# A change to a kernel

A Trainium2 kernel in Tile. Each change is traced through the code before it is run; then its result is given, and at the end why.

## The inputs

From the reference program:

~~~python
D_MODEL = 1024
BATCH = 1
SEQ = 1024
DEPTH = 2
GRID_W = 64
CTX_LEN = 256
HEAD_DIM = 64
BRANCH_W = D_MODEL // 2
MIX_W = 2 * BRANCH_W
NA_HEADS = BRANCH_W // HEAD_DIM
NA_WIN_ROWS = 8
NA_WIN_COLS = 16
GQA_HEADS = BRANCH_W // HEAD_DIM
GQA_KV_HEADS = 2
GQA_GROUP = GQA_HEADS // GQA_KV_HEADS
GQA_KV_W = GQA_KV_HEADS * HEAD_DIM
ROPE_THETA = 10000.0
ROPE_FREQS = HEAD_DIM // 4
Q_BLOCK = 128
RWKV_HEADS = BRANCH_W // HEAD_DIM
DECAY_LORA = 32
ICLR_LORA = 32
HY_WIDTH = BRANCH_W
HY_ORDER = 2
HY_POS_BANDS = 16
HY_POS_DIM = 1 + 2 * HY_POS_BANDS
HY_FILTER_HIDDEN = 64
HY_DECAY_TARGET = 1e-2
HY_FAST_DECAY_PCT = 0.3
HY_SLOW_DECAY_PCT = 1.5
NORM_EPS = 1e-6
RWKV_GN_EPS = 64e-5
N_ATTN_LAYERS = (DEPTH + 1) // 2
N_REC_LAYERS = DEPTH // 2
ATTN_SPLITS = (BRANCH_W, BRANCH_W, BRANCH_W, BRANCH_W, BRANCH_W, GQA_KV_W, GQA_KV_W, BRANCH_W)
ATTN_IN = 6 * BRANCH_W + 2 * GQA_KV_W
RWKV_SHIFT_W = 3 * BRANCH_W + 2 * DECAY_LORA + 2 * ICLR_LORA
~~~

The reference program's inputs, by name, type and shape:

~~~text
x: float32 [1, 1024, 1024]
c: float32 [1, 1024]
ctx: float32 [1, 256, 1024]
c_ctx: float32 [1024]
attn_norm: float32 [1, 1024]
attn_ada_w: float32 [1, 1024, 3072]
attn_ada_b: float32 [1, 3072]
attn_w_in: float32 [1, 1024, 3328]
na_rpb: float32 [1, 8, 15, 31]
gqa_q_gain: float32 [1, 64]
gqa_k_gain: float32 [1, 64]
attn_w_out: float32 [1, 1024, 1024]
rec_norm: float32 [1, 1024]
rec_ada_w: float32 [1, 1024, 3072]
rec_ada_b: float32 [1, 3072]
rec_w_in: float32 [1, 1024, 4224]
rwkv_mu: float32 [1, 1664]
rwkv_w0: float32 [1, 2, 512]
rwkv_w_up: float32 [1, 2, 32, 512]
rwkv_a0: float32 [1, 2, 512]
rwkv_a_up: float32 [1, 2, 32, 512]
rwkv_k_k: float32 [1, 512]
rwkv_k_a: float32 [1, 512]
rwkv_r_k: float32 [1, 8, 64]
rwkv_gn_w: float32 [1, 512]
rwkv_gn_b: float32 [1, 512]
hy_short: float32 [1, 3, 1536]
hy_w1: float32 [1, 33, 64]
hy_b1: float32 [1, 64]
hy_w2: float32 [1, 64, 64]
hy_b2: float32 [1, 64]
hy_w3: float32 [1, 64, 2048]
hy_b3: float32 [1, 2048]
hy_skip: float32 [1, 2, 512]
rec_w_out: float32 [1, 1024, 1024]
final_norm: float32 [1024]
~~~

## The kernel

This version passes the check below. Parts that the changes do not touch are left out, as marked.

~~~python
import math
from contextlib import ExitStack
from itertools import chain
import numpy as np
import concourse.bass as bass
import concourse.tile as tile
from concourse import mybir
F32 = mybir.dt.float32
F32R = mybir.dt.float32r
AF = mybir.ActivationFunctionType
ALU = mybir.AluOpType
AX = mybir.AxisListType
PSUM = bass.MemoryType.PSUM
DRAM = bass.MemoryType.DRAM
D = 1024
NL = 1024
NC_ = 256
NT = NL + NC_
KT = D // 128
BIG = 1.0e30
CHUNKS = [(0, 256), (256, 512), (768, 512)]
def constants():
# ... lines 23 to 36 left out
    cs, sn = np.cos(ang.astype(np.float64)), np.sin(ang.astype(np.float64))
# ... lines 38 to 42 left out
    for ty in range(2):
        for g in range(4):
            c0 = (0, 8, 24, 32)[g]
# ... lines 46 to 93 left out
    win = np.exp(-tn[:, None] * np.abs(dl)).astype(f32)
    order = (4 * np.arange(256).reshape(2, 1, 128) + np.arange(4).reshape(1, 4, 1)).reshape(-1)
    c["k_feats"] = np.ascontiguousarray(feats[order].T)
    c["k_win"] = win[order].reshape(8, 128, 512)
    c["k_ident2"] = np.concatenate([np.eye(64), np.eye(64)], 0).astype(np.float32)
    return c
COL0 = (0, 8, 24, 32)
STG, STP = 5, 4
FB = 2
PB = (1, 1, 1, 1, 1)
HPACE = [(2,1),(3,1),(4,0),(5,0),(8,1),(9,1),(6,2),(7,2),(10,1),(11,1),(12,1),(13,1),(14,0),(15,0)]
FG = (2, 1, 1, 1)
PACE = (5,3,3,3)
NX = 3
XA = 0
A4, B3 = (4, 5, 6, 7), (0, 1, 2)
PLAN = {b: [(b - 29, A4, False)] for b in range(29, 37)}
PLAN[35].append((0, B3, False))
PLAN[36].append((1, B3, False))
PLAN[37] = [(t, (0, 1, 2, 3), True) for t in (6, 7)]
PLAN[38] = [(t, (0, 1, 2, 3), True) for t in (4, 5)]
# ... lines 115 to 123 stand in the diff
    def evac(self, out, in_, w=(1, 1)):
        self.rr += 1
        if self.rr % (w[0] + w[1]) < w[0]:
            self.nc.vector.tensor_copy(out=out, in_=in_)
        else:
            self.nc.scalar.copy(out=out, in_=in_)
    def split(self, hi, lo, full, hi_eng="s", lo_eng="p"):
        nc = self.nc
        if hi_eng == "s":
            nc.scalar.copy(out=hi, in_=full)
        else:
            nc.vector.tensor_copy(out=hi, in_=full)
        e = nc.gpsimd if lo_eng == "p" else nc.vector
        e.tensor_tensor(out=lo, in0=full, in1=hi.bitcast(F32), op=ALU.subtract)
    def run(self):
        nc, tc, a = self.nc, self.tc, self.a
        with ExitStack() as st:
            self.dram = st.enter_context(tc.tile_pool(name="dram", bufs=1, space=DRAM))
            self.cp = st.enter_context(tc.tile_pool(name="const", bufs=1, reuse_waits="tile"))
            self.ident = self.cp.tile([128, 128], F32, name="ident")
            nc.sync.dma_start(out=self.ident, in_=a["k_ident"])
            self.eps = self.cp.tile([128, 1], F32, name="eps")
            nc.vector.memset(self.eps, 1e-6)
            with ExitStack() as l0:
                self.lp = l0.enter_context(tc.tile_pool(name="const0", bufs=1, reuse_waits="tile"))
# ... lines 149 to 152 left out
    def dt(self, shape, name, dt=F32):
        return self.dram.tile(shape, dt, name=name, tag=name)
# ... lines 155 to 161 left out
        ps = pp.tile([128, 512], F32, name="ps_cond", tag="t", bufs=3)
# ... lines 163 to 169 left out
    def ada_columns(self, w_ap, b_ap, g_ap, wp, wq, pp):
# ... lines 171 to 174 left out
        pt = pp.tile([128, 512], F32, name="ps_ac", tag="t", bufs=3)
# ... lines 176 to 180 left out
        def load(g):
            for kind in range(2):
# ... lines 183 to 188 left out
                c0 = kind * D + g * 256
# ... lines 190 to 194 left out
        for g in range(4):
# ... lines 196 to 198 left out
            for kind in range(2):
                for k in range(KT):
                    c0 = k % 4 * 32
                    nc.tensor.matmul(ps[c0:c0 + 32, kind * 256:kind * 256 + 256], self.condT[:, k, :], ws[g, kind][:, k, :],
                                     start=(k < 4), stop=(k >= 4), tile_position=(0, c0))
            rows = wp.tile([128, 512], F32, name="ac_rows", tag="ac_rows", bufs=1)
            self.evac(rows, ps)
            ps = pp.tile([128, 2, 2, 2], F32, name="ps_ac", tag="t", bufs=3)
            for kind in range(2):
                for f in range(2):
                    c0 = kind * 256 + f * 128
# ... lines 210 to 216 left out
    def norm_t(self, xt, tt, xT, wp, pp):
# ... lines 218 to 221 left out
        rs = wp.tile([128, 1], F32, name="nm_rs", tag="nm_rs", bufs=4)
        nc.scalar.activation(out=ss, in_=ss, func=AF.Sqrt, bias=self.eps, scale=1.0 / D)
        nc.vector.reciprocal(out=rs, in_=ss)
# ... lines 225 to 238 left out
        for k, ci, t0, n in cuts:
# ... lines 240 to 244 left out
        for k, ci, t0, n in cuts:
# ... lines 246 to 248 left out
    def norm_mod(self, xt, tt, mods, x, wp, pp):
        nc = self.nc
        ci = 1 if tt < 2 else 0
# ... lines 252 to 256 left out
        rs = wp.tile([128, 1], F32, name="nm_rs", tag="nm_rs", bufs=4)
        nc.vector.reciprocal(out=rs, in_=sd)
# ... lines 259 to 275 left out
    def wload(self):
        nc = self.nc
        w_ap, blocks, wp, raws, _ = self.wq
        if blocks:
            c0, n = blocks.pop(0)
            nk = w_ap.shape[0] // 128
# ... lines 282 to 284 left out
    def wsplit(self):
        w_ap, _, wp, raws, ready = self.wq
        if raws:
            raw, n = raws.pop(0)
            nk = w_ap.shape[0] // 128
# ... lines 290 to 299 left out
    def mm3(self, ps, ahi, alo, bhi, blo, nk=KT):
# ... lines 301 to 306 left out
    def gemm_fm(self, w, sub, x, pp, chunks=CHUNKS):
        hi, lo = w
        s = slice(sub * 128, (sub + 1) * 128)
        for t0, n in chunks:
# ... lines 311 to 316 left out
        ps = pp.tile([128, 512], F32, name="g_ps", tag="g", bufs=3)
# ... lines 318 to 320 left out
    def ada_later(self, jobs, wp, pp):
# ... lines 322 to 324 left out
        last = None
# ... lines 326 to 334 left out
        for w_ap, b_ap, blk, conds, dst in jobs:
            cs = slice(blk * 512, blk * 512 + 512)
# ... lines 337 to 348 left out
            last = acc, cs, b_ap, dst
        finish(*last)
    def layer0(self):
        nc, tc, a = self.nc, self.tc, self.a
        dt = self.dt
        self.G0 = dt([1024, NT], "G0")
        self.QS = {x: [dt([128, NT], f"q{x}{h}") for h in range(8)] for x in "ab"}
        self.KS = {"a": [dt([2, 64, NT], f"ka{h}") for h in range(8)],
                   "b": [dt([2, 64, NT], f"kb{h}") for h in range(2)]}
        self.VA = dt([NT, 512], "VA")
        self.VB = dt([NT, 128], "VB")
        self.M0 = dt([1024, NT], "M0")
        self.X1 = dt([NT, D], "X1")
        self.AD = [dt([2, 3072], f"AD{i}") for i in range(2)]
        with ExitStack() as st:
            xp = st.enter_context(tc.tile_pool(name="l0x", bufs=1, reuse_waits="tile"))
            xhi = xp.tile([128, KT, NT], F32R, name="xhi")
            xlo = []
            wq = st.enter_context(tc.tile_pool(name="g1w", bufs=1, reuse_waits="tile"))
            with ExitStack() as s3:
                wp = s3.enter_context(tc.tile_pool(name="adap", bufs=1, reuse_waits="tile"))
                pp = s3.enter_context(tc.tile_pool(name="adaps", bufs=2, space=PSUM, reuse_waits="tile"))
# ... lines 371 to 395 left out
    def gemm1(self, x, wp):
        nc, tc, a = self.nc, self.tc, self.a
        xa = lambda p, k, t0, n: x[1][k // 2][:, k % 2, t0:t0 + n] if p else x[0][:, k, t0:t0 + n]
        with ExitStack() as st:
            sp = st.enter_context(tc.tile_pool(name="g1s", bufs=1, reuse_waits="tile"))
            pp = st.enter_context(tc.tile_pool(name="g1p", bufs=2, space=PSUM, reuse_waits="tile"))
            gst = ExitStack()
            gp = gst.enter_context(tc.tile_pool(name="g1g", bufs=1, side="right", reuse_waits="tile"))
# ... lines 404 to 412 left out
            for nm, src, f in (("q", "gqa_q_gain", -0.125), ("k", "gqa_k_gain", 1.0)):
# ... lines 414 to 416 left out
                gain[nm] = sp.tile([128, 1], F32, name=f"gain{nm}")
# ... lines 418 to 438 left out
            def normed(w, sub, g, put, dst, b):
                hi = sp.tile([128, NT], F32R, name="hst", tag="hst", bufs=2)
                lo = sp.tile([128, NT], F32R, name="lst", tag="lst", bufs=2)
                for t0, n, ps in self.gemm_fm(w, sub, xa, pp):
# ... lines 443 to 449 left out
                    ri = sq
# ... lines 451 to 463 left out
            def plain(blk, f, put, dst):
                w = self.wnext()
                for sub in range(2):
                    hi = sp.tile([128, NT], F32R, name="hst", tag="hst", bufs=2)
                    lo = sp.tile([128, NT], F32R, name="lst", tag="lst", bufs=2)
                    for t0, n, ps in self.gemm_fm(w, sub, xa, pp):
# ... lines 470 to 477 left out
                        for h, l, src in views:
                            nc.scalar.activation(out=h, in_=src, func=AF.Copy, scale=f)
                            nc.vector.scalar_tensor_tensor(out=l, in0=src, scalar=f, in1=h.bitcast(F32),
                                                           op0=ALU.mult, op1=ALU.subtract)
                    put(dst, hi, lo, (blk % 2) * 2 + sub)
                    step(STP)
            fill = chain(self.bias_tables(),
# ... lines 485 to 487 left out
            def step(n):
                for _ in range(n):
                    next(fill, None)
            gates(11, 512)
            w = self.wnext()
            vf = sp.tile([128, NT], F32, name="vf", tag="gst", bufs=2)
            for t0, n, ps in self.gemm_fm(w, 1, xa, pp):
                self.evac(vf[:, t0:t0 + n], ps)
            vt = sp.tile([128, 10, 128], F32, name="vt", tag="gst", bufs=2)
            for t4 in range(0, 10, 4):
                m = min(4, 10 - t4)
                p3 = pp.tile([128, 4, 128], F32, name="v_t", tag="n", bufs=2)
                for q in range(m):
                    nc.tensor.transpose(p3[:, q, :], vf[:, (t4 + q) * 128:(t4 + q + 1) * 128], self.ident)
                nc.vector.tensor_copy(out=vt[:, t4:t4 + m, :], in_=p3[:, 0:m, :])
            nc.scalar.dma_start(out=self.VB.rearrange("(t p) f -> p t f", p=128), in_=vt)
            normed(w, 0, "k", to_k, self.KS["b"], 0)
            for i, blk in enumerate((8, 9)):
                gates((12, 6)[i], (768, 0)[i])
                w = self.wnext()
                for sub in range(2):
                    normed(w, sub, "q", to_q, self.QS["b"], i * 2 + sub)
            self.vectors(gp, pp)
            gst.close()
# ... lines 512 to 518 stand in the diff
                for tt in range(10):
                    ps = self.gemm_tm(w, 256, x, tt, pp)
                    vo = sp.tile([128, 256], F32, name="vo", tag="vo", bufs=3)
                    self.evac(vo, ps)
                    step(tt % 2)
                    nc.scalar.dma_start(out=self.VA[tt * 128:(tt + 1) * 128, i * 256:(i + 1) * 256], in_=vo)
            for blk in (2, 3):
                plain(blk, 1.0, to_k, self.KS["a"])
            for blk in (0, 1):
# ... lines 528 to 625 stand in the diff
        for g in range(4):
            for qc in range(16):
                off = COL0[g] - 16 * g - qc + 15 + 16
                with self.tc.issue_after(self.last_load.ins):
# ... lines 630 to 728 stand in the diff
            for z in (slice(0, 512), slice(512, 1024)):
                self.split(whi[:, k, z], wlo[:, k, z], raw[:, z])
        self.wo = whi, wlo
        self.m_pool = self.wo_stack.enter_context(self.tc.tile_pool(name="m_even", bufs=1, side="right", reuse_waits="tile"))
    def context_rows(self, pp):
        nc = self.nc
        whi, wlo = self.wo
        p = self.m_pool
        gate = p.tile([128, D], F32, name="mod2", tag="mod2", bufs=1)
        nc.sync.dma_start(out=gate, in_=self.AD[0][1, 2 * D:3 * D].partition_broadcast(128))
        self.xctx = []
        for tt in range(2):
            mh, ml = self.load_m(tt, p)
            xt = p.tile([128, D], F32, name=f"x_c{tt}")
            nc.sync.dma_start(out=xt, in_=self.xsrc(tt))
            self.xctx.append(xt)
            for h in range(2):
                cs = slice(h * 512, h * 512 + 512)
                ps = pp.tile([128, 512], F32, name="c_ps", tag="h")
                n = 0
                for x, w in ((mh, whi), (mh, wlo), (ml, whi)):
                    for k in range(KT):
                        nc.tensor.matmul(ps, x[:, k, :], w[:, k, cs], start=(n == 0), stop=(n == 23))
                        n += 1
                        if n % 6 == 0:
                            yield
                nc.vector.tensor_tensor(out=ps, in0=ps, in1=gate[:, cs], op=ALU.mult)
                nc.vector.tensor_tensor(out=xt[:, cs], in0=xt[:, cs], in1=ps, op=ALU.add)
    def load_m(self, tt, wp):
        nc = self.nc
        m = wp.tile([128, KT, 128], F32, name="m0", tag="xt", bufs=1)
# ... lines 760 to 764 left out
    def gemm2(self, x, wp, pp):
        nc, a = self.nc, self.a
        whi, wlo = self.wo
        for ci, tiles in ((1, range(2)), (0, range(2, 10))):
# ... lines 769 to 775 left out
            for tt in tiles:
# ... lines 777 to 779 left out
                else:
# ... lines 781 to 783 left out
                    for h in range(2):
                        cs = slice(h * 512, h * 512 + 512)
# ... lines 786 to 794 left out
    def layer1(self):
# ... lines 796 to 807 left out
        with ExitStack():
            with ExitStack() as s2:
                xp = s2.enter_context(tc.tile_pool(name="l1x", bufs=1, reuse_waits="tile"))
                xl = [xp.tile([128, KT, NL], F32R, name=f"xl{p}") for p in range(2)]
                cst = ExitStack()
                xp = cst.enter_context(tc.tile_pool(name="l1c", bufs=1, reuse_waits="tile"))
# ... lines 814 to 816 left out
                with ExitStack() as s3:
                    wp = s3.enter_context(tc.tile_pool(name="adap1", bufs=1, reuse_waits="tile"))
                    pp = s3.enter_context(tc.tile_pool(name="adaps1", bufs=2, space=PSUM, reuse_waits="tile"))
# ... lines 820 to 839 left out
        ps = pp.tile([128, 512], F32, name="ps_vec", tag="n", bufs=2)
# ... lines 841 to 845 left out
    def gemm3(self, x):
        nc, tc, a = self.nc, self.tc, self.a
        w_in = a["rec_w_in"]
        LAT = CHUNKS[1:]
        with ExitStack() as st:
            pp = st.enter_context(tc.tile_pool(name="g3p", bufs=2, space=PSUM, reuse_waits="tile"))
            wp = st.enter_context(tc.tile_pool(name="g3w", bufs=1, reuse_waits="tile"))
            hm = self.cp.tile([128, 13], F32, name="hm")
            om = self.cp.tile([128, 13], F32, name="om")
            m0 = self.vofs["rwkv_mu"]
# ... lines 856 to 873 left out
            fill = iter(())
# ... lines 875 to 910 left out
            def conv(w, b, g=None, zdst=None):
                _, ul = padded(w, 0, LAT)
# ... lines 913 to 924 left out
                fs = slice(q * 128, (q + 1) * 128)
# ... lines 926 to 958 left out
            sp = sh.enter_context(tc.tile_pool(name="g3s", bufs=1, reuse_waits="tile"))
            hst = ExitStack()
            hp = hst.enter_context(tc.tile_pool(name="hyw", bufs=1, side="right", reuse_waits="tile"))
            hpp = hst.enter_context(tc.tile_pool(name="hyp", bufs=1, side="right", space=PSUM, reuse_waits="tile"))
# ... lines 963 to 967 left out
            fill = self.hyena(hp, hpp, z)
# ... lines 969 to 982 left out
            rp = rst.enter_context(tc.tile_pool(name="g3r", bufs=1, side="right", reuse_waits="tile"))
            s1 = ExitStack()
            xp = s1.enter_context(tc.tile_pool(name="l1c2", bufs=1, reuse_waits="tile"))
# ... lines 986 to 988 left out
            sp = s1.enter_context(tc.tile_pool(name="g3s1", bufs=1, reuse_waits="tile"))
            mp = s1.enter_context(tc.tile_pool(name="g3m", bufs=1, space=PSUM, reuse_waits="tile"))
# ... lines 991 to 994 left out
            fill = self.rw_gates(rp, mp)
# ... lines 996 to 1007 left out
            sp = st.enter_context(tc.tile_pool(name="g3s2", bufs=1, reuse_waits="tile"))
# ... lines 1009 to 1014 left out
    def rw_init(self):
        nc, tc, a = self.nc, self.tc, self.a
        self.fst = ExitStack()
        self.ep = self.fst.enter_context(tc.tile_pool(name="rwe", bufs=5, side="right", reuse_waits="tile"))
        self.fpst = ExitStack()
        fp = self.fp = self.fpst.enter_context(tc.tile_pool(name="rwf", bufs=2, side="right", reuse_waits="tile"))
        self.pst = ExitStack()
        self.rpa = self.pst.enter_context(tc.tile_pool(name="rwpa", bufs=1, side="right", space=PSUM, reuse_waits="tile"))
# ... lines 1023 to 1025 left out
        C = self.C = {}
# ... lines 1027 to 1065 left out
    def rw_keys(self, j, o, sp, pp):
        nc = self.nc
        kk = sp.tile([128, NT], F32, name="kk", tag="kk", bufs=2)
        for t0, n in CHUNKS:
# ... lines 1070 to 1079 left out
        rows = slice(j * 128, j * 128 + 128)
# ... lines 1081 to 1130 left out
    def rwkv(self):
        nc, tc, a = self.nc, self.tc, self.a
        with ExitStack() as st:
            kp = st.enter_context(tc.tile_pool(name="rwk", bufs=1, reuse_waits="tile"))
            pp = st.enter_context(tc.tile_pool(name="rwp", bufs=1, space=PSUM, reuse_waits="tile"))
            wp = st.enter_context(tc.tile_pool(name="rww", bufs=2, reuse_waits="tile"))
# ... lines 1137 to 1144 left out
            C["LO"].append([kp.tile([128, 4, 128], F32, name=f"LO1{i}") for i in range(5)])
# ... lines 1146 to 1206 left out
        return (self.rpa if tag in "fs" else self.rpb).tile(shape, F32, name=name, tag=tag, bufs=bufs)
# ... lines 1208 to 1214 left out
    def rw_front(self, F, q, wp, bufs):
# ... lines 1216 to 1220 left out
        rows = slice(j * 128, j * 128 + 128)
# ... lines 1222 to 1235 left out
        ps = self.rps([128, 2, 256], "cs_ps", *tags[0])
# ... lines 1237 to 1250 left out
        kv, kf = v3(kk[:, 0]), v3(kk[:, 1])
# ... lines 1252 to 1272 left out
        mask = C["gm"][:, d, :]
        W = 128 if lat else 64
        for h in range(2):
# ... lines 1276 to 1289 left out
            for c in range(2):
                s0, t0 = (0, 32) if d == 0 else (32, 0)
# ... lines 1292 to 1298 left out
        ps = self.rps([128, 4, 128], "bk_ps", *tags[2])
        for ci in range(4):
# ... lines 1301 to 1304 left out
        ps = self.rps([128, 4, 128], "rh_ps", *tags[3])
# ... lines 1306 to 1341 left out
    def rw_solve(self, F, q, n):
# ... lines 1343 to 1346 left out
        rows = slice(F["j"] * 128, F["j"] * 128 + 128)
# ... lines 1348 to 1355 left out
        ps = prod(xt, R, "y_ps")
        Z = wp.tile([128, 4, 128], F32, name="Z", bufs=1)
        nc.scalar.copy(out=Z, in_=ps)
        ps = prod(LO, Z, "z_ps")
        nc.vector.tensor_tensor(out=R, in0=R, in1=ps, op=ALU.subtract)
        ps = prod(xt, R, "w_ps")
# ... lines 1362 to 1367 left out
    def rw_trans(self, F, q):
# ... lines 1369 to 1374 left out
        ps = self.rps([128, 2, 512], "ph_ps", "p", PB[1])[:, :, 0:256].rearrange("p c (k i t) -> p c k i t", k=2, i=2)
        for i in range(2):
            for h in range(2):
                zo = slice(64 * h, 64 * h + 64)
                for k in ((1, 0) if lat else (1,)):
                    for c in range(2):
                        z = slice(64 * c, 64 * c + 64)
                        rhs = BT[z, 2 * i + c, zo] if k else gm[z, h, 2 * i + c, :]
                        nc.tensor.matmul(ps[zo, c, k, i, :], At[z, 2 * h + i, :], rhs, start=True, stop=True,
                                         tile_position=(64 * c, 64 * h))
# ... lines 1385 to 1388 left out
    def rw_scan(self, F, q, Y):
# ... lines 1390 to 1398 left out
        for ci in (range(4) if d == 0 else range(3, -1, -1)):
# ... lines 1400 to 1410 left out
            if lat:
# ... lines 1412 to 1417 left out
                for h, zo in heads:
                    nc.tensor.matmul(yp[zc, i, zo], gm[:, h, ci, :], UV[:, i, c, h, :], start=False, stop=(h == 1),
                                     tile_position=(0, 64 * c))
# ... lines 1421 to 1426 left out
    def rw_bonus(self, j, q):
        nc, C, wp = self.nc, self.C, self.wp
        rows, tok = slice(j * 128, j * 128 + 128), slice(q * 256, q * 256 + 256)
# ... lines 1430 to 1442 left out
        ps = self.rps([128, 256], "bo_ps", "r", PB[4])
# ... lines 1444 to 1446 left out
    def rw_readout(self, j, q, Y, vg):
# ... lines 1448 to 1462 left out
        rs = wp.tile([128, 4], F32, name="grs")
# ... lines 1464 to 1470 left out
        ps = self.rps([128, 2, 128], "yt_ps", "r", PB[4])
# ... lines 1472 to 1482 left out
        m = [wp.tile([128, 256], F32R, name="m1", tag="m1", bufs=3) for _ in range(2)]
# ... lines 1484 to 1498 left out
    def dft(self, mats, kc, zc, zs, wp, pp, out, W=512, done=None):
# ... lines 1500 to 1533 left out
    def hyena_hidden(self, pp):
        nc, tc, a = self.nc, self.tc, self.a
        self.h2 = self.lp.tile([65, NL], F32, name="hh2")
        with ExitStack() as st:
            kp = st.enter_context(tc.tile_pool(name="hkh", bufs=1, side="right", reuse_waits="tile"))
# ... lines 1539 to 1557 left out
    def hyena_kernels(self, pp):
# ... lines 1559 to 1561 left out
        with ExitStack() as st:
            kp = st.enter_context(tc.tile_pool(name="hkk", bufs=1, side="right", reuse_waits="tile"))
# ... lines 1564 to 1587 left out
                        win = wp.tile([128, W], F32, name="win", tag="hwin", bufs=2)
# ... lines 1589 to 1616 left out
                                hs[0] = wp.tile([128, 2, W], F32, name="hs", tag="hs", bufs=2)
# ... lines 1618 to 1662 left out
                    hs = wp.tile([128, 2, W], F32, name="hs", tag="hs" + t, bufs=2)
# ... lines 1664 to 1716 left out
class Final:
    def __init__(self, k, st):
        self.k, self.nc, self.tc, self.a = k, k.nc, k.tc, k.a
        self.p = st.enter_context(self.tc.tile_pool(name="fw", bufs=1, side="right", reuse_waits="tile"))
        self.ssq = k.ep.tile([128, 8, 2], F32, name="fssq", bufs=1)
        self.w, self.x2, self.nm = {}, {}, 0
        k.m3 = {}
        self.cs = [slice(512 * h, 512 * h + 512) for h in range(2)]
    def take(self, pool, tag, dt=F32R, shape=(128, 512)):
        return pool.tile(list(shape), dt, name="f" + tag, tag=tag,
                         bufs=1 if tag in "LX" else 5 if pool is self.k.ep else 7)
# ... lines 1728 to 1772 left out
        rs = self.k.ep.tile([128, 1], F32, name="frs", tag="frs", bufs=3)
# ... lines 1774 to 1782 left out
    def after(self, b):
        nc, k, take = self.nc, self.k, self.take
        ep, wp = k.ep, k.wp
        four = lambda f: [[f(i, h) for h in range(2)] for i in range(2)]
        if b == 28:
            self.raws = [take(wp, "gm", F32) for _ in range(2)]
            self.gate1 = [take(ep, t, F32) for t in ("AKR", "BT")]
            for h in range(2):
                nc.sync.dma_start(out=self.gate1[h], in_=k.AD[1][0, 2 * D + 512 * h:2 * D + 512 * h + 512].partition_broadcast(128))
            self.fm = [take(ep, t) for t in ("R", "gm")]
            for n in range(4, 8):
                self.weights(n, four(lambda i, h: self.p.tile([128, 512], F32R, name=f"fw{n}{i}{h}")))
        if 28 < b < 36:
            self.resid(b - 29, [take(wp, t, F32) for t in ("AKR", "BT")])
        if b == 31:
            self.fm += [take(wp, "R") for _ in range(4)]
        if b == 33:
            lx = [take(ep, t, F32R, (128, D)) for t in "LX"]
            self.weights(0, four(lambda i, h: take(ep, "LO0")))
            self.weights(1, [[t[:, z] for z in self.cs] for t in lx])
        if b == 34:
            self.weights(2, four(lambda i, h: take(wp, "gm")))
            self.weights(3, [[take(wp, "gm"), take(wp, "R")], [take(wp, "R"), take(ep, "LO0")]])
        if b == 36:
            self.resid(7, [take(ep, t, F32) for t in ("AKR", "BT")])
            k.m3[4] = take(ep, "R", F32R, (128, 2, 256))
        if b == 37:
            for q, t in ((3, "R"), (2, "AKR"), (1, "BT")):
                k.m3[q] = take(ep, t, F32R, (128, 2, 256))
            self.fn = [take(ep, t, F32) for t in ("R", "gm")]
            for h in range(2):
                nc.sync.dma_start(out=self.fn[h], in_=self.a["final_norm"][self.cs[h]].partition_broadcast(128))
        for t, ks, last in PLAN.get(b, ()):
            self.project(t, ks, last)
# ... lines 1817 to 1822 left out
        elif n not in ("c", "c_ctx", "final_norm", "gqa_q_gain", "gqa_k_gain"):
# ... lines 1824 to 1843 left out
~~~

## The check

Each version is built for the chip and then run in the instruction-level simulator with its race detector on. The run must end, and the outputs must be finite and agree with the reference within bounds. A version can fail by a data race, a semaphore race, a deadlock, NaN or inf, wrong values, a read of memory that it has not written, or a refusal by the build. The simulator fills memory that was never written with NaN and refuses most reads of bytes that still belong to an earlier tile. Tile gives a tile its slot at its first write; tiles of one tag take their slots in the order in which the code first writes them, while other ready work may be reordered; a deadlock over slots is found when the kernel is built.

## Change 1, to the kernel above

~~~diff
--- before.py
+++ after.py
@@ -115,9 +115,25 @@
 PLAN[39] = [(t, (0, 1, 2, 3), True) for t in (2, 3)]
 PLAN[40] = [(t, (3,), True) for t in (0, 1)]
 INVS = (0,2,5)
+class Ordered:
+    def __init__(self, nc, tc):
+        self.pe, self.tc, self.on = nc.tensor, tc, False
+    def keep(self, ins):
+        if self.on:
+            self.tc.keep_in_program_order(ins)
+        return ins
+    def matmul(self, *args, **kw):
+        return self.keep(self.pe.matmul(*args, **kw))
+    def transpose(self, *args, **kw):
+        return self.keep(self.pe.transpose(*args, **kw))
+class Core:
+    def __init__(self, nc, tc):
+        self.nc, self.tensor = nc, Ordered(nc, tc)
+    def __getattr__(self, name):
+        return getattr(self.nc, name)
 class K:
     def __init__(self, nc, tc, a, stop=None):
-        self.nc, self.tc, self.a = nc, tc, a
+        self.nc, self.tc, self.a = Core(nc, tc), tc, a
         self.stop = stop
         self.wo = None
         self.rr = 0
@@ -512,7 +528,8 @@
             self.hyena_hidden(pp)
             self.qk0 = ExitStack()
             p = self.qk0.enter_context(tc.tile_pool(name="qk0", bufs=1, side="right", reuse_waits="tile"))
-            self.first = self.load_k(p, self.KS["b"][0], 2), [self.load_q(p, self.QS["b"][hh], 2) for hh in range(2)]
+            self.first = (self.load_k(p, self.KS["b"][0], 1),
+                          [[self.load_q(p, self.QS["b"][hh], t0, n, f"q{n}", 2) for hh in range(2)] for t0, n in CHUNKS[:2]])
             gates(7, 256)
             for i, blk in enumerate((4, 5)):
                 w = self.wnext()
@@ -528,98 +545,145 @@
                 plain(blk, -0.125, to_q, self.QS["a"])
             for _ in fill:
                 pass
-    def load_q(self, pool, qs, bufs=4):
-        q = pool.tile([128, NT], F32R, name="q", tag="q", bufs=bufs)
-        self.nc.sync.dma_start(out=q.bitcast(F32), in_=qs)
+    def load_q(self, pool, qs, t0, n, tag="q", bufs=6):
+        q = pool.tile([128, 2, n], F32R, name="q", tag=tag, bufs=bufs)
+        for part in range(2):
+            for h in range(2):
+                self.nc.sync.dma_start(out=q[64 * h:64 * h + 64, part].bitcast(F32), in_=qs[64 * part:64 * part + 64, t0:t0 + n])
         return q
     def load_k(self, pool, ks, bufs=4):
-        nc = self.nc
-        k = []
+        k = pool.tile([128, NT], F32R, name="k", tag="k", bufs=bufs)
+        self.nc.sync.dma_start(out=k.bitcast(F32), in_=ks.rearrange("a d t -> (a d) t"))
+        return k
+    def qk(self, ps, q, k):
         for part in range(2):
-            t = pool.tile([128, NT], F32R, name="k", tag="k", bufs=bufs)
-            for h in range(2):
-                nc.sync.dma_start(out=t[64 * h:64 * h + 64, :].bitcast(F32), in_=ks[part])
-            k.append(t)
-        return k
-    def qk(self, ps, q, k, ks):
-        self.nc.tensor.matmul(ps, q, k[0][ks], start=True, stop=False)
-        self.nc.tensor.matmul(ps, q, k[1][ks], start=False, stop=True)
-    def probs_t(self, p, nch, pool, pp):
-        nc = self.nc
-        pt = pool.tile([128, nch, 128], F32, name="pt", tag="pt", bufs=3)
-        for c4 in range(0, nch, 4):
-            m = min(4, nch - c4)
-            ps = pp.tile([128, 4, 128], F32, name="pt_ps", tag="t", bufs=2)
-            for c in range(m):
-                nc.tensor.transpose(ps[:, c, :], p[:, (c4 + c) * 128:(c4 + c + 1) * 128], self.ident)
-            self.evac(pt[:, c4:c4 + m, :], ps[:, 0:m, :], w=(1, 2))
-        return pt
-    def dense(self, q, k, nk, pool, pp, rs, hh):
-        nc = self.nc
-        p = pool.tile([128, nk], F32, name="p", tag="p", bufs=3)
-        mn = None
-        for s0 in range(0, nk, 512):
-            n = min(512, nk - s0)
-            ps = pp.tile([128, 512], F32, name="s_ps", tag="s", bufs=3)
-            self.qk(ps[:, 0:n], q, k, (slice(None), slice(s0, s0 + n)))
-            nm = pool.tile([128, 1], F32, name="mn", tag="mn", bufs=8)
-            nc.vector.tensor_scalar(out=p[:, s0:s0 + n], in0=ps[:, 0:n], scalar1=1.0, scalar2=mn, op0=ALU.mult,
-                                    op1=ALU.min, accum_out=nm)
-            mn = nm
-        nc.scalar.activation(out=p[:, 0:nk], in_=p[:, 0:nk], func=AF.Exp, bias=mn, scale=-1.0,
-                             accum_out=rs[:, hh:hh + 1])
-        return self.probs_t(p, nk // 128, pool, pp)
-    def pv_pair(self, v, pts, rs, out, g, pool, pp):
-        nc = self.nc
-        o = pp.tile([128, 128], F32, name="o_ps", tag="o", bufs=1)
-        nch = len(v)
-        for c in range(nch):
-            for hh in range(2):
-                nc.tensor.matmul(o[64 * hh:64 * hh + 64, :], v[c][hh], pts[hh][:, c, :], start=(c == 0),
-                                 stop=(c == nch - 1), tile_position=(0, 64 * hh))
-        ri = pool.tile([128, 2], F32, name="ri", tag="ri", bufs=4)
-        nc.vector.reciprocal(out=ri, in_=rs)
-        rb = pp.tile([128, 128], F32, name="rb_ps", tag="t", bufs=2)
-        for hh in range(2):
-            nc.tensor.matmul(rb[64 * hh:64 * hh + 64, :], ri[:, hh:hh + 1].to_broadcast([128, 64]), self.ident,
-                             start=True, stop=True, tile_position=(0, 64 * hh))
-        t = pool.tile([128, 128], F32, name="fin", tag="fin", bufs=2)
-        z = (lambda x: x.rearrange("p (r c) -> p r c", c=out.shape[2])) if len(out.shape) == 3 else (lambda x: x)
-        nc.vector.tensor_tensor(out=z(t), in0=z(rb), in1=g, op=ALU.mult)
-        nc.vector.tensor_tensor(out=out, in0=z(o), in1=z(t), op=ALU.mult)
+            self.nc.tensor.matmul(ps, q[part], k, start=(part == 0), stop=(part == 1))
     def attention(self):
         nc, tc = self.nc, self.tc
         with ExitStack() as st:
-            pool = st.enter_context(tc.tile_pool(name="atp", bufs=1, reuse_waits="tile"))
-            pp = st.enter_context(tc.tile_pool(name="atps", bufs=2, space=PSUM, reuse_waits="tile"))
-            self.attn_b(pool, pp)
-            self.qk0.close()
-            self.attn_a(pool, pp, self.hyena_kernels(pp))
+            self.pool = st.enter_context(tc.tile_pool(name="atp", bufs=1, reuse_waits="tile"))
+            self.ap = st.enter_context(tc.tile_pool(name="atps", bufs=2, space=PSUM, reuse_waits="tile"))
+            self.fill = iter(())
+            nc.tensor.on = True
+            prev = None
+            for u in chain(self.units_b(), self.units_a()):
+                self.mix(u["s"], prev)
+                prev = u
+            self.mix([], prev)
+            for _ in self.fill:
+                pass
+            nc.tensor.on = False
             self.m_first = self.load_m(2, self.m_pool)
-    def attn_b(self, pool, pp):
-        nc = self.nc
-        vb = pool.tile([128, 10, 128], F32, name="vb", tag="vw", bufs=1)
-        nc.sync.dma_start(out=vb, in_=self.VB.rearrange("(t p) f -> p t f", p=128))
+    def mix(self, s, prev):
+        t, steps = (prev["t"], prev["steps"]) if prev else ([], 0)
+        for i in range(max(len(s), len(t))):
+            if i < len(t):
+                t[i]()
+            if i < len(s):
+                s[i]()
+            if i == 1 and steps > 1:
+                next(self.fill, None)
+        for _ in range(steps - 1 if steps > 1 else steps):
+            next(self.fill, None)
+        if prev:
+            prev["o"]()
+    def softmax(self, p, mn, rs):
+        self.nc.scalar.activation(out=p, in_=p, func=AF.Exp, bias=mn, scale=-1.0, accum_out=rs)
+    def min_of(self, p, ps, mn):
+        nm = self.pool.tile([128, 1], F32, name="mn", tag="mn", bufs=8)
+        self.nc.vector.tensor_scalar(out=p, in0=ps, scalar1=1.0, scalar2=mn, op0=ALU.mult, op1=ALU.min, accum_out=nm)
+        return nm
+    def flips(self, pt, p, c0, n):
+        ps = self.ap.tile([128, 4, 128], F32, name="pt_ps", tag="t", bufs=2)
+        for c in range(n):
+            self.nc.tensor.transpose(ps[:, c, :], p[:, (c0 + c) * 128:(c0 + c + 1) * 128], self.ident)
+        self.evac(pt[:, c0:c0 + n, :], ps[:, 0:n, :], w=(1, 2))
+    def unit(self, s, v, pt, rs, out, g, steps, after=None):
+        nc, pool, pp = self.nc, self.pool, self.ap
+        groups, block = pt
+        def fin():
+            o = pp.tile([128, 128], F32, name="o_ps", tag="o", bufs=1)
+            vs = v()
+            nch = len(vs)
+            for c in range(nch):
+                for hh in range(2):
+                    nc.tensor.matmul(o[64 * hh:64 * hh + 64, :], vs[c][hh], block(hh, c), start=(c == 0),
+                                     stop=(c == nch - 1), tile_position=(0, 64 * hh))
+            ri = pool.tile([128, 2], F32, name="ri", tag="ri", bufs=4)
+            nc.vector.reciprocal(out=ri, in_=rs)
+            rb = pp.tile([128, 128], F32, name="rb_ps", tag="t", bufs=2)
+            for hh in range(2):
+                nc.tensor.matmul(rb[64 * hh:64 * hh + 64, :], ri[:, hh:hh + 1].to_broadcast([128, 64]), self.ident,
+                                 start=True, stop=True, tile_position=(0, 64 * hh))
+            t = pool.tile([128, 128], F32, name="fin", tag="fin", bufs=2)
+            z = (lambda x: x.rearrange("p (r c) -> p r c", c=out.shape[2])) if len(out.shape) == 3 else (lambda x: x)
+            nc.vector.tensor_tensor(out=z(t), in0=z(rb), in1=g, op=ALU.mult)
+            nc.vector.tensor_tensor(out=out, in0=z(o), in1=z(t), op=ALU.mult)
+            if after:
+                after()
+        return {"s": s, "t": groups, "o": fin, "steps": steps}
+    def dense_unit(self, q, k, nk, v, out, g, steps, after):
+        pool = self.pool
+        rs = pool.tile([128, 2], F32, name="rs", tag="rs", bufs=6)
+        both = nk <= 512
+        st = {}
+        def score(hh, s0, n):
+            if s0 == 0 and not (both and hh):
+                st["p", hh] = pool.tile([128, 2 * nk if both else nk], F32, name="p", tag="p", bufs=3)
+                if both:
+                    st["p", 1] = st["p", 0]
+            p = st["p", hh][:, hh * nk if both else 0:][:, 0:nk]
+            ps = self.ap.tile([128, 512], F32, name="s_ps", tag="s", bufs=3)
+            self.qk(ps[:, 0:n], q[hh], k[hh][:, s0:s0 + n])
+            st["m", hh] = self.min_of(p[:, s0:s0 + n], ps[:, 0:n], st.get(("m", hh)))
+            if s0 + n == nk:
+                self.softmax(p, st["m", hh], rs[:, hh:hh + 1])
+        nb = nk // 128
+        def flip(hh, c0, n):
+            if c0 == 0:
+                st["t", hh] = pool.tile([128, 2 * nb if both else nb, 128], F32, name="pt", tag="pt", bufs=3)
+            self.flips(st["t", hh], st["p", hh], c0, n)
+        s = [lambda hh=hh, s0=s0: score(hh, s0, min(512, nk - s0)) for hh in range(2) for s0 in range(0, nk, 512)]
+        if both:
+            t = [lambda c0=c0: flip(0, c0, min(4, 2 * nb - c0)) for c0 in range(0, 2 * nb, 4)]
+            block = lambda hh, c: st["t", 0][:, hh * nb + c, :]
+        else:
+            t = [lambda hh=hh, c0=c0: flip(hh, c0, min(4, nb - c0)) for hh in range(2) for c0 in range(0, nb, 4)]
+            block = lambda hh, c: st["t", hh][:, c, :]
+        return self.unit(s, lambda: v, (t, block), rs, out, g, steps, after)
+    def units_b(self):
+        nc, pool = self.nc, self.pool
+        vb = []
+        for i, (c0, n) in enumerate(((0, 4), (4, 4), (8, 2))):
+            t = pool.tile([128, 4, 128], F32, name=f"vb{i}", tag=f"vw{i}", bufs=1)
+            nc.sync.dma_start(out=t[:, 0:n], in_=self.VB[c0 * 128:(c0 + n) * 128].rearrange("(t p) f -> p t f", p=128))
+            vb += [t[:, c] for c in range(n)]
         for j in range(4):
             kv = j // 2
             if j == 0:
-                ks, q = self.first
-            else:
-                if j == 2:
-                    ks = self.load_k(pool, self.KS["b"][kv])
-                q = [self.load_q(pool, self.QS["b"][2 * j + hh]) for hh in range(2)]
-            g = pool.tile([128, NT], F32, name="g", tag="g", bufs=2)
-            nc.sync.dma_start(out=g, in_=self.G0[512 + j * 128:640 + j * 128, :])
-            v = [[vb[:, c, kv * 64:kv * 64 + 64]] * 2 for c in range(10)]
-            for t0, n in CHUNKS:
+                k = self.first[0]
+            elif j < 3:
+                k = self.load_k(pool, self.KS["b"][kv])
+            if j == 1:
+                self.qk0.close()
+                self.fill = self.hyena_kernels(self.ap)
+            v = [[vb[c][:, kv * 64:kv * 64 + 64]] * 2 for c in range(10)]
+            for ci, (t0, n) in enumerate(CHUNKS):
+                if j == 0 and ci < 2:
+                    q = self.first[1][ci]
+                else:
+                    q = [self.load_q(pool, self.QS["b"][2 * j + hh], t0, n) for hh in range(2)]
+                g = pool.tile([128, n], F32, name="g", tag="g", bufs=3)
+                rows = slice(512 + j * 128, 640 + j * 128)
+                nc.sync.dma_start(out=g, in_=self.G0[rows, t0:t0 + n])
                 nch = 2 if t0 == 0 else 10
                 m = pool.tile([128, 512], F32, name="mst", tag="mst", bufs=2)
                 for slot in range(n // 128):
-                    qs = slice(t0 + slot * 128, t0 + slot * 128 + 128)
-                    rs = pool.tile([128, 2], F32, name="rs", tag="rs", bufs=4)
-                    pts = [self.dense(q[hh][:, qs], ks, nch * 128, pool, pp, rs, hh) for hh in range(2)]
-                    self.pv_pair(v[:nch], pts, rs, m[:, slot * 128:slot * 128 + 128], g[:, qs], pool, pp)
-                nc.sync.dma_start(out=self.M0[512 + j * 128:640 + j * 128, t0:t0 + n], in_=m[:, 0:n])
+                    z = slice(slot * 128, slot * 128 + 128)
+                    last = (slot + 1) * 128 == n
+                    put = (lambda m=m, n=n, rows=rows, t0=t0: nc.sync.dma_start(out=self.M0[rows, t0:t0 + n], in_=m[:, 0:n])) if last else None
+                    yield self.dense_unit([[q[hh][:, p, z] for p in range(2)] for hh in range(2)], [k, k], nch * 128,
+                                          v[:nch], m[:, z], g[:, z], 1 if j else 0, put)
     def bias_tables(self):
         nc, a = self.nc, self.a
         tg = self.TG = self.dt([8, 64, 23, 32], "TG")
@@ -630,99 +694,94 @@
                     nc.sync.dma_start(out=tg[:, g * 16 + qc], in_=a["na_rpb"][:, :, off:off + 32])
                 if qc % 4 == 3:
                     yield
-    def attn_a(self, pool, pp, fill):
-        nc, a = self.nc, self.a
+    def units_a(self):
+        nc, a, pool = self.nc, self.a, self.pool
         va = self.VA[256:NT, :].rearrange("(rc r c) f -> r c rc f", r=4, c=64)
         for j in range(4):
-            if j == 3:
-                for _ in fill:
-                    pass
-                if not self.wo:
-                    self.load_wo(pool)
-                fill = self.context_rows(pp)
-            q, k, g = [], [], None
-            for hh in range(2):
-                q.append(self.load_q(pool, self.QS["a"][2 * j + hh]))
-                k.append(self.load_k(pool, self.KS["a"][2 * j + hh]))
-            g = pool.tile([128, NT], F32, name="g", tag="g", bufs=2)
-            nc.sync.dma_start(out=g, in_=self.G0[j * 128:j * 128 + 128, :])
             fs = slice(j * 128, j * 128 + 128)
             hs = [slice(hh * 64, hh * 64 + 64) for hh in range(2)]
-            vc = pool.tile([128, 2, 128], F32, name="vc", tag="vc", bufs=2)
-            nc.sync.dma_start(out=vc, in_=self.VA[0:256, fs].rearrange("(t p) f -> p t f", p=128))
-            vw = pool.tile([128, 4, 4, 128], F32, name="vw", tag="vw", bufs=1)
-            for gi in range(4):
-                for r in range(4):
-                    nc.sync.dma_start(out=vw[32 * r:32 * r + 32, gi], in_=va[r, COL0[gi]:COL0[gi] + 32, :, fs])
-            m = pool.tile([128, 512], F32, name="mst", tag="mst", bufs=2)
-            for slot in range(2):
-                qs = slice(slot * 128, slot * 128 + 128)
-                rs = pool.tile([128, 2], F32, name="rs", tag="rs", bufs=4)
-                pts = [self.dense(q[hh][:, qs], k[hh], 256, pool, pp, rs, hh) for hh in range(2)]
-                self.pv_pair([[vc[:, c, hs[hh]] for hh in range(2)] for c in range(2)], pts, rs, m[:, qs], g[:, qs], pool, pp)
-            nc.sync.dma_start(out=self.M0[fs, 0:256], in_=m[:, 0:256])
-            for ty in range(2):
-                t0 = NC_ + ty * 512
-                mask = pool.tile([128, 4, 384], F32, name="namask", tag="namask", bufs=1)
-                nc.sync.dma_start(out=mask, in_=a["k_namask"][4 * ty:4 * ty + 4].rearrange("b p k -> p b k"))
+            k = [self.load_k(pool, self.KS["a"][2 * j + hh]) for hh in range(2)]
+            for ci, (t0, n) in enumerate(CHUNKS):
+                ty = ci - 1
+                q = [self.load_q(pool, self.QS["a"][2 * j + hh], t0, n) for hh in range(2)]
+                g = pool.tile([128, n], F32, name="g", tag="g", bufs=3)
+                nc.sync.dma_start(out=g, in_=self.G0[fs, t0:t0 + n])
                 m = pool.tile([128, 512], F32, name="mst", tag="mst", bufs=2)
+                put = lambda m=m, n=n, t0=t0, fs=fs: nc.sync.dma_start(out=self.M0[fs, t0:t0 + n], in_=m[:, 0:n])
+                if ci == 0:
+                    vc = pool.tile([128, 2, 128], F32, name="vc", tag="vc", bufs=2)
+                    nc.sync.dma_start(out=vc, in_=self.VA[0:256, fs].rearrange("(t p) f -> p t f", p=128))
+                    cv = [[vc[:, c, hs[hh]] for hh in range(2)] for c in range(2)]
+                    for slot in range(2):
+                        z = slice(slot * 128, slot * 128 + 128)
+                        yield self.dense_unit([[q[hh][:, p, z] for p in range(2)] for hh in range(2)], k, 256, cv,
+                                              m[:, z], g[:, z], 1 if j < 3 else 0, put if slot else None)
+                    vw = []
+                    for gi in range(4):
+                        t = pool.tile([128, 4, 128], F32, name=f"vw{gi}", tag=f"vw{gi}", bufs=1)
+                        for r in range(4):
+                            nc.sync.dma_start(out=t[32 * r:32 * r + 32], in_=va[r, COL0[gi]:COL0[gi] + 32, :, fs])
+                        vw.append(t)
+                    continue
                 mv = m.rearrange("p (r c) -> p r c", c=64)
-                gv = g[:, t0:t0 + 512].rearrange("p (r c) -> p r c", c=64)
+                gv = g.rearrange("p (r c) -> p r c", c=64)
                 for gi in range(4):
-                    rs = pool.tile([128, 2], F32, name="rs", tag="rs", bufs=4)
-                    pts = []
-                    for hh in range(2):
-                        tt = pool.tile([128, 12, 32], F32, name="tt", tag="tt", bufs=4)
-                        m0 = 4 - 4 * ty
-                        t0_ = self.TG[2 * j + hh, 16 * gi, m0, :]
-                        win = bass.AP(tensor=t0_.tensor, offset=t0_.offset, ap=[[32, 8], [23 * 32, 16], [1, 384]])
-                        nc.sync.dma_start(out=tt.rearrange("p m k -> p (m k)"), in_=win)
-                        pts.append(self.na_block(q[hh], k[hh], tt, mask[:, gi, :], ty, gi, pool, pp, rs, hh))
-                    v = [[vw[:, gi, ty + c, hs[hh]] for hh in range(2)] for c in range(3)]
-                    v += [[vc[:, c, hs[hh]] for hh in range(2)] for c in range(2)]
+                    if (j, ty, gi) == (2, 0, 3):
+                        for _ in self.fill:
+                            pass
+                        self.load_wo(pool)
+                    if (j, ty, gi) == (3, 0, 1):
+                        self.fill = self.context_rows(self.ap)
                     cs = slice(16 * gi, 16 * gi + 16)
-                    self.pv_pair(v, pts, rs, mv[:, ::-1, cs], gv[:, ::-1, cs], pool, pp)
-                    if j < 3:
-                        for _ in range(4):
-                            next(fill, None)
-                        if (j, ty, gi) == (2, 0, 2):
-                            for _ in fill:
-                                pass
-                            self.load_wo(pool)
-                    else:
-                        for _ in range((0, 0, 2, 2, 3, 3, 3, 3)[ty * 4 + gi]):
-                            next(fill, None)
-                nc.sync.dma_start(out=self.M0[fs, t0:t0 + 512], in_=m)
-        for _ in fill:
-            pass
-    def na_block(self, q, k, tt, mask, ty, gi, pool, pp, rs, hh):
-        nc = self.nc
-        bias = pool.tile([128, 384], F32, name="bias", tag="bias", bufs=3)
-        nc.gpsimd.tensor_tensor(out=bias, in0=mask, in1=tt.rearrange("p m c -> p (m c)"), op=ALU.subtract)
-        q0 = NC_ + ty * 512 + gi * 128
-        qv = q[:, q0:q0 + 128]
-        kv = [x[:, NC_:].rearrange("p (r c) -> p r c", c=64) for x in k]
-        p = pool.tile([128, 640], F32, name="pn", tag="p", bufs=3)
-        ps = pp.tile([128, 512], F32, name="s_ps", tag="s", bufs=3)
-        self.qk(ps[:, 0:256], qv, k, (slice(None), slice(0, 256)))
-        m1 = pool.tile([128, 1], F32, name="mn", tag="mn", bufs=8)
-        nc.vector.tensor_scalar(out=p[:, 384:640], in0=ps[:, 0:256], scalar1=1.0, scalar2=None, op0=ALU.mult, op1=ALU.min,
-                                accum_out=m1)
-        ps = pp.tile([128, 512], F32, name="s_ps", tag="s", bufs=3)
-        self.qk(ps[:, 0:384].rearrange("p (r c) -> p r c", c=32), qv, kv,
-                (slice(None), slice(4 * ty, 4 * ty + 12), slice(COL0[gi], COL0[gi] + 32)))
-        mn = pool.tile([128, 1], F32, name="mn", tag="mn", bufs=8)
-        nc.vector.tensor_tensor_reduce(out=p[:, 0:384], in0=ps[:, 0:384], in1=bias, scale=1.0, scalar=m1,
-                                       op0=ALU.add, op1=ALU.min, accum_out=mn)
-        nc.scalar.activation(out=p, in_=p, func=AF.Exp, bias=mn, scale=-1.0, accum_out=rs[:, hh:hh + 1])
-        return self.probs_t(p, 5, pool, pp)
+                    v = [[vw[gi][:, ty + c, hs[hh]] for hh in range(2)] for c in range(3)] + cv
+                    steps = (0, 0, 2, 2, 3, 3, 3, 3)[ty * 4 + gi] if j == 3 else 2
+                    z = slice(gi * 128, gi * 128 + 128)
+                    yield self.window_unit([[q[hh][:, p, z] for p in range(2)] for hh in range(2)], k, j, ty, gi, v,
+                                           mv[:, ::-1, cs], gv[:, ::-1, cs], steps, put if gi == 3 else None)
+    def window_unit(self, q, k, j, ty, gi, v, out, g, steps, after):
+        nc, pool, a = self.nc, self.pool, self.a
+        rs = pool.tile([128, 2], F32, name="rs", tag="rs", bufs=6)
+        mask = pool.tile([128, 384], F32, name="namask", tag="namask", bufs=4)
+        nc.sync.dma_start(out=mask, in_=a["k_namask"][4 * ty + gi])
+        bias = []
+        for hh in range(2):
+            tt = pool.tile([128, 384], F32, name="tt", tag="tt", bufs=4)
+            m0 = 4 - 4 * ty
+            t0_ = self.TG[2 * j + hh, 16 * gi, m0, :]
+            win = bass.AP(tensor=t0_.tensor, offset=t0_.offset, ap=[[32, 8], [23 * 32, 16], [1, 384]])
+            nc.sync.dma_start(out=tt, in_=win)
+            b = pool.tile([128, 384], F32, name="bias", tag="bias", bufs=3)
+            nc.gpsimd.tensor_tensor(out=b, in0=mask, in1=tt, op=ALU.subtract)
+            bias.append(b)
+        st = {}
+        def near(hh):
+            ps = self.ap.tile([128, 512], F32, name="s_ps", tag="s", bufs=3)
+            kv = k[hh][:, NC_:].rearrange("p (r c) -> p r c", c=64)[:, 4 * ty:4 * ty + 12, COL0[gi]:COL0[gi] + 32]
+            self.qk(ps[:, 0:384].rearrange("p (r c) -> p r c", c=32), q[hh], kv)
+            st["m", hh] = pool.tile([128, 1], F32, name="mn", tag="mn", bufs=8)
+            nc.vector.tensor_tensor_reduce(out=st["p"][:, hh, 0:384], in0=ps[:, 0:384], in1=bias[hh], scale=1.0, scalar=st["c", hh],
+                                           op0=ALU.add, op1=ALU.min, accum_out=st["m", hh])
+            self.softmax(st["p"][:, hh], st["m", hh], rs[:, hh:hh + 1])
+        def ctx(hh):
+            if hh == 0:
+                st["p"] = pool.tile([128, 2, 640], F32, name="pn", tag="p", bufs=3)
+            ps = self.ap.tile([128, 512], F32, name="s_ps", tag="s", bufs=3)
+            self.qk(ps[:, 0:256], q[hh], k[hh][:, 0:256])
+            st["c", hh] = self.min_of(st["p"][:, hh, 384:640], ps[:, 0:256], None)
+        def flip(c0, n):
+            if c0 == 0:
+                st["t"] = pool.tile([128, 10, 128], F32, name="pt", tag="pt", bufs=3)
+            self.flips(st["t"], st["p"].rearrange("p h k -> p (h k)"), c0, n)
+        s = [lambda f=f, hh=hh: f(hh) for hh in range(2) for f in (ctx, near)]
+        t = [lambda c0=c0, n=n: flip(c0, n) for c0, n in ((0, 4), (4, 4), (8, 2))]
+        return self.unit(s, lambda: v, (t, lambda hh, c: st["t"][:, 5 * hh + c, :]), rs, out, g, steps, after)
     def load_wo(self, pool):
         nc, a = self.nc, self.a
         self.wo_stack = ExitStack()
         p = self.wo_stack.enter_context(self.tc.tile_pool(name="wo", bufs=1, side="right", reuse_waits="tile"))
         whi = p.tile([128, KT, D], F32R, name="wo_hi")
         wlo = p.tile([128, KT, D], F32R, name="wo_lo")
-        raws = [pool.tile([128, NT], F32R, name="q", tag="q", bufs=4).bitcast(F32) for _ in range(2)]
+        raws = [pool.tile([128, D], F32R, name="q", tag="q", bufs=6).bitcast(F32) for _ in range(2)]
         for k in range(KT):
             raw = raws[k % 2]
             nc.sync.dma_start(out=raw[:, 0:D], in_=a["attn_w_out"][k * 128:(k + 1) * 128, :])
~~~

### Trace

1. Hunks in order.
 - `Ordered`/`Core` wrap `nc.tensor`; while `on`, each matmul and transpose goes to `tc.keep_in_program_order`.
 - `gemm1`: pool `qk0` now holds one k tile and q tiles under tags `q256` and `q512`.
 - `load_q`: `[128, 2, n]` per chunk, four DMAs. `load_k`: one `[128, NT]` tile. `qk` is rewritten.
 - `attention`/`mix`: units, with flips and PV one unit behind the scores. `dense_unit`, `units_b`, `units_a` and `window_unit` replace the old loops. Tags: p, pt, q, k, g, rs, mst, vw0..3, namask; PSUM s, t, o.
 - `load_wo`: raws become `[128, D]` in tag q, bufs 6.

2. Do the scores keep their value? Formerly q was [qhi; qlo] on the partitions, against [khi; khi], then [klo; klo]. Now `q[64 * h:64 * h + 64, part]` takes `qs[64 * part:64 * part + 64, ...]`, so q[0] = [qhi; qhi] and q[1] = [qlo; qlo], while `"a d t -> (a d) t"` gives k = [khi; klo]. Both sums hold the same four products. Every partition of both parts is written: h covers 0-63 and 64-127. The moving width is at most 512, one bank.

3. `qk0` space: 5120 + 2·2048 + 2·4096 = 17408 bytes, against 4·5120 = 20480 before. Is it closed too early? `self.qk0.close()` runs when the generator enters j = 1. The loop calls `self.mix(u["s"], prev)` before advancing, so every j = 0 score is emitted by then. The later flips and PV of that last unit read p, pt, vb, g and rs, none from `qk0`.

4. `atp` bytes per partition.
 - Before: p 15360, pt 15360, q 20480, k 20480, vw 8192, g 10240, mst 4096, tt 6144, namask 6144, bias 4608, vc 2048, fin 1024 = 114176.
 - After: p 15360, pt 15360, q 6·4096 = 24576, k 20480, vw 4·2048 = 8192, g 3·2048 = 6144, mst 4096, tt 6144, namask 4·1536 = 6144, bias 4608, vc 2048, fin 1024 = 114176.
 The sums are equal. Only `rs` grows, by two 8-byte tiles before padding. The neighbouring pool totals are left out.

5. PSUM printed: s 3, t 2, o 1, and `h` at the pool default of 2, which makes 8 banks, as before. PV writes `o[64 * hh:...]` for two heads, both with `start=(c == 0)`. The Trainium skill's PSUM page states that a first matmul clears bits per bank and written quadrants; 0-63 and 64-127 are disjoint quadrants, so neither head wipes the other.

6. Can ordered TensorE work lock on p (3 slots)? Take unit n at nk = 1280, with p(n-1,0) and p(n-1,1) live. Trip i = 0: `t[0]`, then `s[0]` takes the third slot for p(n,0). Trips 1 and 2 finish the hh = 0 flips (c0 = 4, 8). Trip 3: `s[3]` needs a slot for p(n,1), and p(n-1,0) had its last reader in `t[2]`. Trip 5 ends both lists. Each needed release is earlier in the code, so program order adds no cycle.

7. pt (3 slots): `t[0]` of unit n takes one beside the two of n-1. `t[3]` needs pt(n-1,0), whose last reader is `prev["o"]()`, emitted at the end of the preceding mix. A window unit uses one pt of 10 blocks. PSUM s and t tiles are filled and read within one call; o lives inside `fin`. These close.

8. Lagged readers of the other tags.
 - g: chunk c is still read by the last `fin` after chunk c+1's load; three slots cover two live tiles.
 - mst: next chunk's tile is first written in its own `fin`, after the previous `after()`.
 - rs: a handful live at most out of 6. bias: the fourth write needs (n,0), read by an already emitted `near(0)`.
 - q: the raws at (2,0,3) join two ci = 0 tiles and two ci = 1 tiles, six in all, and ci = 0 has no later reader.

9. Tag vw0..2 is shared by vb and the window values with bufs 1. Is vw0 loaded before the last b unit's PV is emitted? That `fin` comes in the mix of units_a j = 0 slot 0; the vw loads come after slot 1 is yielded. The same spacing covers j to j+1. vb2 writes two of its four blocks, and `for c in range(n)` takes only those two. vc has two slots, so cv survives the next j's load.

10. Dense context unit, nk = 256: `both`; p is `[128, 512]`, head hh at columns 256·hh. One flip of four blocks; `hh * nb + c` gives 0..3. `st["p", 1]` is set in the hh = 0 trip, ahead of its use.

11. Window unit: ctx0, near0, ctx1, near1. `ctx` writes columns 384-639 and sets `st["c", hh]` before `near` reads it and writes 0-383, so Exp reads 640 written columns. Flips cover 4 + 4 + 2 blocks; `5 * hh + c` pairs c = 0..2 with vw rows ty..ty+2 (maximum 3) and c = 3, 4 with cv. q column gi·128 of a chunk at 256 or 768 equals the old `q0`. Each VectorE op keeps a single PSUM tensor input; the GpSimd subtract has SBUF operands only.

12. Captured names: `put` binds m, n, t0 and its rows or fs by default arguments; `s` and `t` bind hh and c0; each unit owns its `st`. No late binding reaches a wrong chunk.

13. Fill. `hyena_kernels` starts after `qk0` closes, since at j = 1 `self.fill = self.hyena_kernels(self.ap)` comes after `self.qk0.close()`. It is exhausted at (2,0,3) before `load_wo` opens right-side pools. Does `context_rows` read M0 too early? The context `put` of j = 3 is emitted in the mix of (3,0,0); fill is set at (3,0,1) and first stepped when (3,0,2) is prev, with steps 2. Its reads follow the writes in the code, and Tile tracks the dependency.

14. `Ordered` offers `matmul` and `transpose`, which are all the printed TensorE calls; other names pass through `__getattr__`. The form `keep_in_program_order` accepts cannot be checked here, nor can the hyena body, which is left out.

15. Weighing: no fault is found in the printed lines. The riskiest new access is the bufs-1 vw tag shared by vb and the window values one unit behind, closed by loading vw only after the second context `yield`. A pass is forecast; the remaining doubt is a build refusal or a slot cycle in left-out lines.

Verdict before the run: it passes the check (chance of passing: 79 in 100).

### Result

The version passed the check. It also gave the right result on a Trainium2 chip.

## Why change 1 passed

A near version produced NaN or inf:

~~~text
NonfiniteError: M0_96 has 16384 nan elements, 12.5%
~~~

From that version to this one:

~~~diff
--- before.py
+++ after.py
@@ -699,6 +699,4 @@
         va = self.VA[256:NT, :].rearrange("(rc r c) f -> r c rc f", r=4, c=64)
         for j in range(4):
-            if j == 3:
-                self.fill = self.context_rows(self.ap)
             fs = slice(j * 128, j * 128 + 128)
             hs = [slice(hh * 64, hh * 64 + 64) for hh in range(2)]
@@ -733,4 +731,6 @@
                             pass
                         self.load_wo(pool)
+                    if (j, ty, gi) == (3, 0, 1):
+                        self.fill = self.context_rows(self.ap)
                     cs = slice(16 * gi, 16 * gi + 16)
                     v = [[vw[gi][:, ty + c, hs[hh]] for hh in range(2)] for c in range(3)] + cv
~~~

The weak point is where `self.fill` becomes `context_rows`, because units now run one behind: a unit's `after()` store is emitted in the next unit's `mix`. In the near version `if j == 3:` set the fill before the first j = 3 `yield`. That unit's `mix` has prev = (2,1,3), with steps 2, so `next(self.fill, None)` ran `context_rows` into `load_m(0, p)`. At that point the j = 3 context `put`, which writes `self.M0[fs, t0:t0 + n]` for rows 384-511 and tokens 0-255, had not been emitted. A dependency follows code order, so nothing made the read wait for it.

The message fits. A token tile is 1024 x 128 = 131072 elements, and the missing rows are 128 x 128 = 16384, which is 12.5%.

Now `if (j, ty, gi) == (3, 0, 1):` sets the fill. The `put` comes out in the `mix` of (3,0,0), and the first advance comes with prev = (3,0,2). The rule comes from the code's order, with the simulator's NaN fill showing the breach. On a chip the near version would likely read stale DRAM (not run).

The trace in hindsight. The forecast was right. Step 13 decided it: it asked whether `context_rows` reads M0 too early and placed the `put` in the mix of (3,0,0) and the first step at prev (3,0,2). Both recount correctly.

Step 15 put the most risk on "the bufs-1 vw tag", and its argument that this access is closed holds; the near version broke instead at the placement of `context_rows`, which step 13 had already closed. The byte sums recount to 114176 both before and after, and to 17408 against 20480 for `qk0`.

Step 14 left the form that `keep_in_program_order` accepts and the hyena body open; step 4 left the neighbouring pools open. The pass, in the simulator and on the chip, settles these for this build.

To carry over. When a change delays each unit's store by one turn, find for every interleaved generator that reads the stored DRAM the first `next` that can reach it, counting the steps of the previous unit, and check that the store has been emitted before it.
